# A change to a kernel

A Trainium2 kernel in raw Bass. Each change is traced through the code before it is run; then its result is given, and at the end why.

## The inputs

From the reference program:

~~~python
D_MODEL = 1024
BATCH = 1
SEQ = 128
DEPTH = 2
DEC_BATCH = 1
DEC_SEQ = 128
PAST_LEN = 128
GRID_W = 64
GLA_HEADS = 4
GLA_DK = 64
GLA_DV = 128
GLA_KEY = GLA_HEADS * GLA_DK
GLA_VAL = GLA_HEADS * GLA_DV
GLA_GATE_RANK = 16
GLA_GATE_NORM = 16.0
GLA_CHUNK = 64
CONV_CH = 256
CONV_WIDTH = 31
NA_HEADS = 4
NA_HD = 64
NA_DIM = NA_HEADS * NA_HD
NA_WIN_ROWS = 8
NA_WIN_COLS = 16
NA_QBLOCK = 16
NA_KBLOCK = NA_QBLOCK + NA_WIN_COLS
MIX_WIDTH = GLA_VAL + CONV_CH + NA_DIM
IN_SPLITS = (GLA_KEY, GLA_KEY, GLA_VAL, GLA_VAL, 2 * GLA_GATE_RANK, 2 * CONV_CH, NA_DIM, NA_DIM, NA_DIM)
IN_WIDTH = 2 * GLA_KEY + 2 * GLA_VAL + 2 * GLA_GATE_RANK + 2 * CONV_CH + 3 * NA_DIM
N_EXPERTS = 64
TOP_K = 8
N_GROUPS = 8
TOPK_GROUPS = 4
EXPERT_DIM = 256
SHARED_DIM = 256
ROUTED_SCALE = 2.5
MOE_BLOCK = 128
EPS = 1e-6
kernel_name = 'hybrid_gla_conv_natten_moe_diffusion_step'
~~~

The reference program's inputs, by name, type and shape:

~~~text
x_prompt: float32 [1, 128, 1024]
x_sample: float32 [1, 128, 1024]
state_gla: float32 [1, 2, 2, 4, 64, 128]
cache_na_k: float32 [1, 2, 4, 128, 64]
cache_na_v: float32 [1, 2, 4, 128, 64]
c: float32 [1, 1024]
c_ctx: float32 [1024]
w_ada: float32 [2, 1024, 6144]
b_ada: float32 [2, 6144]
norm_mix: float32 [2, 1024]
norm_ffn: float32 [2, 1024]
w_in: float32 [2, 1024, 2848]
gla_w_gate: float32 [2, 2, 16, 256]
gla_b_gate: float32 [2, 2, 256]
gla_out_norm: float32 [2, 128]
conv_dw: float32 [2, 31, 256]
conv_dw_b: float32 [2, 256]
conv_ln_g: float32 [2, 256]
conv_ln_b: float32 [2, 256]
conv_pw: float32 [2, 256, 256]
na_q_norm: float32 [2, 64]
na_k_norm: float32 [2, 64]
na_rpb: float32 [2, 4, 15, 31]
w_out: float32 [2, 1024, 1024]
router_w: float32 [2, 1024, 64]
router_bias: float32 [2, 64]
exp_w_gate: float32 [2, 64, 1024, 256]
exp_w_up: float32 [2, 64, 1024, 256]
exp_w_down: float32 [2, 64, 256, 1024]
sh_w_gate: float32 [2, 1024, 256]
sh_w_up: float32 [2, 1024, 256]
sh_w_down: float32 [2, 256, 1024]
~~~

## The kernel

This version passes the check below. Parts that the changes do not touch are left out, as marked.

~~~python
import concourse.bass as bass
from concourse import mybir
F32 = mybir.dt.float32
BF16 = mybir.dt.bfloat16
I32 = mybir.dt.int32
ALU = mybir.AluOpType
ACT = mybir.ActivationFunctionType
AX = mybir.AxisListType
P = 128
D = 1024
KT = D // P
DEPTH = 2
STREAMS = 2
HEADS = 4
DK = 64
DV = 128
PAIRS = HEADS // 2
# ... lines 18 to 21 left out
GRID_W = 64
# ... lines 23 to 27 left out
EXPERTS = 64
# ... lines 29 to 35 left out
LEVELS = 7
# ... lines 37 to 44 left out
IN_CHUNKS = [(1536, 544), (2080, 768), (0, 512), (512, 512), (1024, 512)]
I_CONV, I_NAX, I_QK, I_V, I_GG = range(5)
OUT_CHUNKS = 2
PRE_SLOTS = 3
CHUNKS = [("in", I_CONV), ("in", I_NAX), ("ada", 0), ("in", I_QK), ("ada", 1), ("in", I_V), ("ada", 2), ("in", I_GG)]
CHUNKS += [("ada", m) for m in range(3, ADA_CHUNKS)] + [("out", half) for half in range(OUT_CHUNKS)] + [("shared", 0)]
AT = {chunk: n for n, chunk in enumerate(CHUNKS)}
# ... lines 52 to 55 left out
UNITS_IN = [(I_CONV, 0, 2 * RANK, True, None)] + [(I_CONV, 2 * RANK + P * j, P, True, None) for j in range(4)]
# ... lines 57 to 61 left out
LAST_UNIT = [max(u for u, unit in enumerate(UNITS_IN) if unit[0] == c) for c in range(len(IN_CHUNKS))]
PROJ_BANKS = (6, 7)
# ... lines 64 to 69 stand in the diff
          HALVES, FOUR, HALVES, UNEVEN, HALVES, UNEVEN, FOUR, HALVES, HALVES, UNEVEN, HALVES, FOUR]
PASSES = len(WIDTHS)
WIDE = [sum(ws.count(w) for ws in WIDTHS) for w in range(5)]
def placed():
    at = {w: sum(WIDE[w + 1:]) for w in range(1, 5)}
# ... lines 75 to 88 left out
R_DW, R_DWB, R_LNG, R_LNB, R_ON, R_QN, R_KN, R_END = 0, 31, 32, 33, 34, 35, 36, 37
LASTING = """stored const_step x_loaded c_sig c_step y_out c_loaded const_set first_in0 first_in1 first_in2 first_in3
# ... lines 91 to 100 stand in the diff
S_ready X_shown X_kept gu_done silu_done act_done turned turn_kept Y_shown Y_kept scattered left_in left_base left_hot left_G left_Xs
# ... lines 102 to 110 left out
def build(nc, A):
# ... lines 112 to 119 left out
    h = sb("h", [P, STREAMS, D])
    store = sb("store", [P, 5632])
# ... lines 122 to 128 stand in the diff
    nax = work[:, 0:1536].rearrange("p (s n) -> p s n", s=STREAMS)
# ... lines 130 to 132 left out
    kT = mid[:, 512:1024].rearrange("p (a n) -> p a n", a=PAIRS)
    v = mid[:, 1024:2048].rearrange("p (s n) -> p s n", s=STREAMS)
    gg = mid[:, 2048:3072].rearrange("p (s n) -> p s n", s=STREAMS)
    la = mid[:, 3072:4096].rearrange("p (s a n) -> p s a n", s=STREAMS, a=2)
# ... lines 137 to 139 left out
    sm = sb("sm", [P, 256])
    ident = sb("ident", [P, P])
    flip = sb("flip", [P, P])
    pick = sb("pick", [P, 4, STREAMS, P])
    mf = sb("mf", [P, LEVELS + 1, P])
    mb = sb("mb", [P, LEVELS + 1, P])
    suf = sb("suf", [P, 2, P])
# ... lines 147 to 164 left out
    expert_no = sb("expert_no", [P, EXPERTS])
# ... lines 166 to 181 left out
    p0 = arena.take(512).rearrange("p (h k) -> p h k", h=HEADS)
    p1 = arena.take(1024).rearrange("p (h k) -> p h k", h=HEADS)
# ... lines 184 to 190 stand in the diff
    nq = h[:, :, :].rearrange("p s n -> p (s n)")[:, 1024:2048].rearrange("p (s n) -> p s n", s=2)
    E = h[:, :, :].rearrange("p s (l n) -> p s l n", n=P)
    X = hT[:, :, :].rearrange("p k n -> p (k n)").rearrange("p (b l n) -> p b l n", b=2, n=P)
    tm = sb("tm", [P, LEVELS + 1, P])
    hflat = h[:, :, :].rearrange("p s n -> p (s n)")
# ... lines 196 to 199 left out
    acts = kT[:, :, :]
    turn = v[:, 0, :]
# ... lines 202 to 213 stand in the diff
    biased = naf[:, 128:256].rearrange("p (s n) -> p s n", s=2)
# ... lines 215 to 220 left out
    load = naf[0:EXPERTS, 836:900]
# ... lines 222 to 224 left out
    own_load = naf[0:EXPERTS, 1092:1156]
    own_key = naf[0:EXPERTS, 1156:1220]
    keys = naf[0:EXPERTS, 1220:1284]
    order = naf[0:EXPERTS, 1284:1348]
    order_i = route[0:EXPERTS, 192:256].bitcast(mybir.dt.int32)
# ... lines 230 to 233 left out
    ps = nc.alloc_psum_tensor("ps", [P, 8, 512], F32)
    def bank(b, lo=0, hi=512):
        return ps[:, b, lo:hi]
# ... lines 237 to 253 left out
        for kt in range(KT):
# ... lines 255 to 336 left out
    def dma_in(eng, out, in_, sem):
        eng.dma_start(out, in_).then_inc(sem, 16)
    def pre_slot(n):
        return n % PRE_SLOTS
    def pre_loaded(eng, n):
        eng.wait_ge(chunk_in[pre_slot(n)], 16 * (n // PRE_SLOTS + 1))
    def slot_gate_up(slot):
# ... lines 344 to 353 stand in the diff
        return slot_gate_up(slot).rearrange("p (a k n) -> p a k n", a=2, k=KT)[:, :, k, :]
    def down(slot, j, half):
        return slot_down(slot).rearrange("p (j n) -> p j n", j=2)[:, j, 512 * half:512 * (half + 1)]
    def chunk_used(eng, n):
        kind, i = CHUNKS[n]
        if kind == "in":
            eng.wait_ge(s["proj_done"], LAST_UNIT[i] + 1)
# ... lines 361 to 367 stand in the diff
    gate_in = [s["gate_in0"], s["gate_in1"], s["gate_in2"], s["gate_in3"], s["gate_in4"]]
# ... lines 369 to 371 left out
    layer = layers.__enter__()
    following = (layer + 1) % DEPTH
# ... lines 374 to 380 stand in the diff
                slot = ring[:, pre_slot(n), :]
                sem = chunk_in[pre_slot(n)]
                kind, m = CHUNKS[n]
                if kind == "ada":
                    dma_in(sp, ada_weights(pre_slot(n)), ada_columns(layer, ADA_FIRST + m) if m < ADA_LATER else
                           ada_columns(following, m - ADA_LATER), sem)
# ... lines 387 to 399 stand in the diff
                        dma_in(sp, vec[r0:r1, :], A[name][layer], s["small_in"])
# ... lines 401 to 408 left out
                    for dr in range(2):
                        dma_in(sp, wg[RANK * dr:RANK * (dr + 1), 256 * dr:256 * (dr + 1)],
                               A["gla_w_gate"][layer, dr], s["small_in"])
                        dma_in(sp, wg[32:33, 256 * dr:256 * (dr + 1)],
                               A["gla_b_gate"][layer, dr:dr + 1, :], s["small_in"])
                        for e in range(2):
# ... lines 415 to 425 stand in the diff
                            sp.dma_start(
                                biasr[64 * half:64 * (half + 1), hh, :].rearrange("p (r k) -> p r k", k=GRID_W),
                                rpb_window(A["na_rpb"], layer, hh, half)).then_inc(s["attn_in"], 16)
# ... lines 429 to 431 left out
            sp.wait_ge(s["order_ready"], 1)
            def gate_up_free(k):
                slot = expert_slot(k)
# ... lines 435 to 444 left out
            def down_free(k):
                slot = expert_slot(k)
# ... lines 447 to 466 left out
        def rsqrt_dve(link, ss, v, r0, t, r, scale):
            link(nc.vector.tensor_scalar(v, ss, scale, EPS, ALU.mult, ALU.add))
            link(nc.vector.tensor_scalar(r.bitcast(I32), v.bitcast(I32), -0.5, RSQRT_SEED, ALU.mult, ALU.add))
            nc.vector.tensor_scalar(r0, v, -0.5, None, ALU.mult)
            for _ in range(3):
                link(nc.vector.tensor_tensor(t, r, r, ALU.mult))
                link(nc.vector.tensor_tensor(t, t, r0, ALU.mult))
                link(nc.vector.scalar_tensor_tensor(out=r, in0=t, scalar=1.5, in1=r, op0=ALU.add, op1=ALU.mult))
        def numbers(k, part):
            at, n = ((0, 2), (20, 16), (10, 2), (100, 4), (120, 4), (140, 2))[k]
# ... lines 477 to 482 stand in the diff
        def decayed(eng, tt, g):
            st, a, dr = g // 4, g // 2 % 2, g % 2
            eng.wait_ge(s["E_ready"], g + 1)
            if g >= 2:
                eng.wait_ge(s["pair_shown"], 2 * (g - 1))
# ... lines 488 to 496 left out
            last.then_inc(s["X_ready"], 1)
# ... lines 498 to 500 left out
        def _(pe):
            mm = nc.tensor.matmul
            def show(n, st, b):
# ... lines 504 to 524 stand in the diff
                    pe.wait_ge(s["la_ready"], STREAMS)
# ... lines 526 to 534 stand in the diff
                    if u == mine[0]:
                        pre_loaded(pe, AT["in", c])
                    if u >= len(PROJ_BANKS):
                        pe.wait_ge(s["proj_kept"], u - len(PROJ_BANKS) + 1)
                    c0, w, by_channel, st = UNITS_IN[u][1:]
                    cw = IN_CHUNKS[c][1]
# ... lines 541 to 622 left out
            def decays(g):
                st, a, dr = g // 4, g // 2 % 2, g % 2
                if g:
                    pe.wait_ge(s["E_ready"], g)
# ... lines 627 to 630 left out
                last.then_inc(s["decay_shown"], 1)
# ... lines 632 to 649 stand in the diff
                    if st == 0:
                        pe.wait_ge(s["cat_na"], 1)
                    else:
                        pe.wait_ge(s["ada_kept"], ADA_CHUNKS)
                for e in range(2):
                    pe.wait_ge(s["att_ready"], 2 * (g // 2) + e + 1)
                    hh = 2 * a + e
# ... lines 657 to 669 left out
            for e in range(2):
                for a in range(PAIRS):
                    hh, i = 2 * a + e, 2 * e + a
                    c0 = 2 * HEADS * DK + DK * hh
# ... lines 674 to 680 left out
            pe.wait_ge(s["proj_kept"], len(UNITS_IN))
            for g in range(8):
# ... lines 683 to 686 left out
                    decays(g + 2)
# ... lines 688 to 737 stand in the diff
            last.then_inc(s["g2_shown"], 1)
            shared = pre_slot(AT["shared", 0])
# ... lines 740 to 751 left out
            for st in range(STREAMS):
                last = mm(ps[0:EXPERTS, 2, 192:192 + EXPERTS], sel[:, st, :], ones[:, 0:EXPERTS], start=(st == 0),
# ... lines 754 to 759 stand in the diff
                nc.tensor.transpose(ps[0:EXPERTS, 6, P * st2:P * (st2 + 1)], place[:, st2, :], ident[:])
# ... lines 761 to 771 stand in the diff
            shared_gate_up(0, range(3, KT)).then_inc(s["sh_gu"], 1)
# ... lines 773 to 891 left out
        def _(act):
            count = [0]
            def link(ins):
                count[0] += 1
                ins.then_inc(s["act_step"], 1)
# ... lines 897 to 919 stand in the diff
# ... lines 920 to 971 left out
            for st in range(STREAMS):
                act.wait_ge(s["max_ready"], st + 1)
                for e in range(2):
                    for a in range(PAIRS):
# ... lines 976 to 978 left out
                        last = nc.scalar.activation((p0, p1)[st][:, i, :], scores_in, ACT.Exp,
                                                    bias=mx[:, 4 * st + i:4 * st + i + 1],
                                                    accum_out=p_sum[:, 4 * st + i:4 * st + i + 1])
# ... lines 982 to 989 left out
            for g in range(8):
# ... lines 991 to 993 left out
                if g >= 2:
                    act.wait_ge(s["X_ready"], g - 1)
                nc.scalar.activation(E[:, g % 2, :, :], two(0).rearrange("p (l n) -> p l n", n=P), ACT.Exp)\
                  .then_inc(s["E_ready"], 1)
                if g <= ADA_CHUNKS - ADA_GLA:
                    keep_ada(ADA_GLA - 1 + g)
                if g == 1:
                    act.wait_ge(s["pv_shown"], 1)
                    nc.scalar.copy(cat[:, 6:8, :], bank(4).rearrange("p (a n) -> p a n", a=2)).then_inc(s["cat_na"], 1)
                if g == ADA_LATER - ADA_GLA + 1:
                    act.wait_ge(s["ada_kept"], ADA_LATER)
                    load_bias(act, layer, ADA_FIRST, ADA_CHUNKS, s["bias_in"])
# ... lines 1006 to 1040 stand in the diff
                    last = nc.scalar.copy(g2[:, st, 512 * half:512 * (half + 1)], bank(G2_BANKS[2 * st + half]))
# ... lines 1042 to 1047 stand in the diff
            def keep_X(b, half):
# ... lines 1049 to 1052 left out
            for st in range(STREAMS):
                act.wait_ge(s["sh_turned"], st + 1)
                nc.scalar.copy(sh_actT[:, st, :], bank(4 + st, 0, FF)).then_inc(s["sh_kept"], 1)
# ... lines 1056 to 1098 left out
        def _(dve):
            count = [0]
            def link(ins):
                count[0] += 1
                ins.then_inc(s["dve_step"], 1)
                dve.wait_ge(s["dve_step"], count[0])
            tt, ts, stt = nc.vector.tensor_tensor, nc.vector.tensor_scalar, nc.vector.scalar_tensor_tensor
# ... lines 1106 to 1122 stand in the diff
                link(stt(out=z, in0=bank(st), scalar=0.0, in1=z, op0=ALU.min, op1=ALU.subtract))
                ts(z, z, 1.0 / 16.0, None, ALU.mult).then_inc(s["la_ready"], 1)
# ... lines 1125 to 1128 left out
            dve.wait_ge(s["vec_ready"], 1)
# ... lines 1130 to 1140 left out
                    ins.then_inc(s["tap"], 1)
# ... lines 1142 to 1148 stand in the diff
            r = numbers(N_QK, 4)
# ... lines 1150 to 1180 left out
            tt(p1, p1, p_inv[:, 4:8].unsqueeze(2).broadcast_to([P, 4, 2 * P]), ALU.mult).then_inc(s["p_ready"], 1)
            def combine(g):
                st, a, dr = g // 4, g // 2 % 2, g % 2
                n = LEVELS + (dr == 0)
                for e in range(2):
                    dve.wait_ge(s["pair_shown"], 2 * g + e + 1)
                    if st == 1 and dr == 0:
                        dve.wait_ge(s["o_shown"], 2 * a + e + 1)
                    b = (2, 6)[e]
# ... lines 1190 to 1201 stand in the diff
            dve.wait_ge(s["pv_shown"], 1)
# ... lines 1203 to 1213 stand in the diff
                o_copy = hflat[:, 1024 + 512 * st:1536 + 512 * st].rearrange("p (h n) -> p h n", n=DV)
# ... lines 1215 to 1217 left out
                rsqrt_dve(link, *[numbers(N_GLA + st, j) for j in range(5)], 1.0 / DV)
# ... lines 1219 to 1244 stand in the diff
            link(last)
# ... lines 1246 to 1286 left out
            link(tt(keys, own_key, keys, ALU.is_gt))
# ... lines 1288 to 1295 stand in the diff
            link(nc.vector.tensor_reduce(any_left, load, AX.X, ALU.max))
# ... lines 1297 to 1379 left out
        def _(pool):
# ... lines 1381 to 1425 left out
            pool.wait_ge(s["X_ready"], 1)
            for g in range(1, 8):
                decayed(pool, nc.gpsimd.tensor_tensor, g)
            pool.wait_ge(s["st_kept"], 1)
            for dr in range(2):
# ... lines 1431 to 1436 stand in the diff
            pool.sem_clear(per_layer)
    layers.__exit__(None, None, None)
    with nc.Block() as block:
        @block.sync
        def _(sp):
            sp.dma_start(A["y_prompt"][0], x[:, 0, :]).then_inc(s["y_out"], 16)
            sp.dma_start(A["y_sample"][0], x[:, 1, :]).then_inc(s["y_out"], 16)
# ... lines 1444 to 1465 left out
~~~

## The check

Each version is built for the chip and then run in the instruction-level simulator with its race detector on. The run must end, and the outputs must be finite and agree with the reference within bounds. A version can fail by a data race, a semaphore race, a deadlock, NaN or inf, wrong values, a read of memory that it has not written, or a refusal by the build. The simulator fills memory that was never written with NaN and refuses most reads of bytes that still belong to an earlier tile.

## Change 1, to the kernel above

~~~diff
--- before.py
+++ after.py
@@ -64,6 +64,8 @@
 MIX_BANKS = (2, 3, 6, 7)
 STORES = 4
 G2_BANKS = (0, 1, 3, 7)
+G1_BANKS = (4, 5, 0, 1)
+H_BANKS = ((3, 7), (4, 5))
 TILE = 32
 HALVES, UNEVEN, FOUR = (2, 2), (3, 1), (1, 1, 1, 1)
 WIDTHS = [HALVES, FOUR, (4,), UNEVEN, (2, 1, 1), HALVES, FOUR, UNEVEN, HALVES, HALVES, UNEVEN, FOUR, HALVES, UNEVEN,
@@ -91,10 +93,10 @@
 first_done first_kept first_bias""".split()
 SIGNALS = """matrices bias_next small_in vec_in norm_in attn_in shared_in chunk_in0 chunk_in1 chunk_in2
 gate_in0 gate_in1 gate_in2 gate_in3 gate_in4 down_in0 down_in1 down_in2 down_in3 down_in4 act_step dve_step ada_done ada_kept bias_in square_done
-mod_shown h_ready hT_shown hT_ready vec_shown vec_ready proj_done proj_kept z_shown la_log la_ready
+mod_shown mod_ready diag_ready hT_shown hT_ready vec_shown vec_ready proj_done proj_kept z_shown la_log la_ready
 conv_sig tap conv_ready convT_shown ctok_ready convB_shown conv_neg cact_ready pw_shown cat_conv nq_ready
 kco_ready nT_shown nT_ready bias_ready scores_shown max_ready p_exp p_ready pT_shown pT_ready pv_shown cat_na
-decay_shown E_ready X_ready pair_shown masked att_ready o_shown go_ready goT_shown cat_gla st_pre
+decay_shown E_ready X_ready pair_shown masked att_ready o_shown go_ready goT_shown g1_shown g1_kept h_shown h_copied cat_gla st_pre
 st_exp kd_ready st_shown st_kept mix_shown x_mid logits_shown scored g2_shown g2_kept hs1 hs2 hs3 ordered tables_shown
 tables_kept order_shown sorted_shown order_ready
 rest1 rest2 chosen_ready counted places sh_gu sh_silu sh_act sh_turned sh_kept sh_done G_ready
@@ -122,7 +124,8 @@
     ada = store[:, 0:1536].rearrange("p (c n) -> p c n", c=ADA_CHUNKS)
     wr = store[:, 1536:2048].rearrange("p (k e) -> p k e", k=KT)
     wpw = store[:, 2048:2560].rearrange("p (c n) -> p c n", c=2)
-    gbc = store[:, 2560:3584]
+    diag = store[:, 2560:2816].rearrange("p (s n) -> p s n", s=STREAMS)
+    gains = store[0:2 * KT, 2816:2944]
     hT = store[:, 3584:5632].rearrange("p (k n) -> p k n", k=KT)
     slot4_gate_up = store[:, ADA_FIRST * P:ADA_FIRST * P + 2 * KT * FF]
     work = sb("work", [P, 1536 + 5120])
@@ -184,7 +187,6 @@
     kd = arena.take(512).rearrange("p (a n) -> p a n", a=2)
     kco = arena.take(HEADS * DK)
     att = p0.rearrange("p (b e) i -> p b e i", b=2)
-    att2 = p1[:, 0, :]
     qd = p1[:, 2:4, :].rearrange("p b (r i) -> p b r i", r=2)
     assert arena.at <= SLOT
     sq = h[:, :, :].rearrange("p s n -> p (s n)")[:, 0:1024].rearrange("p (s n) -> p s n", s=2)
@@ -202,12 +204,14 @@
     sh_actT = v[:, 0, :].rearrange("p (s n) -> p s n", s=STREAMS)
     hs = mid[:, 2048:5120].bitcast(BF16).rearrange("p (c s k n) -> p c s k n", c=3, s=STREAMS, k=KT)
     X_e = h[:, :, :].rearrange("p s (k n) -> p s k n", k=KT)
+    h_by_k = X_e
     hTf = hT[:, :, :].rearrange("p k n -> p (k n)")
     Y = hTf[:, D:2 * D]
     tmf = tm[:].rearrange("p l n -> p (l n)")
     G = [tmf[:, 128 * b:128 * (b + 1)].bitcast(BF16).rearrange("p (s n) -> p s n", s=STREAMS)
          for b in range(2)]
     S = tmf[:, 384:640].rearrange("p (s n) -> p s n", s=STREAMS)
+    g1 = [tmf[:, 0:512], tmf[:, 512:1024], hflat[:, 1024:1536], hflat[:, 1536:2048]]
     tables = tmf[0:EXPERTS, 0:4 * P].rearrange("p (a n) -> p a n", a=4)
     naf = work[:, 0:1536]
     scores = naf[:, 0:128].rearrange("p (s n) -> p s n", s=2)
@@ -344,10 +348,10 @@
         return ring[:, slot, 0:2 * KT * FF] if slot < RING else slot4_gate_up
     def slot_down(slot):
         return ring[:, slot, 2 * KT * FF:SLOT] if slot < RING else slot4_down
-    def load_gate_up(eng, slot, weights, sem):
+    def load_gate_up(eng, slot, weights, sem, rows="(p k) n -> p k n"):
         for j, w in enumerate(weights):
             dma_in(eng, slot_gate_up(slot)[:, KT * FF * j:KT * FF * (j + 1)].rearrange("p (k n) -> p k n", k=KT),
-                   w.rearrange("(p k) n -> p k n", k=KT), sem)
+                   w.rearrange(rows, k=KT), sem)
     def load_down(eng, slot, w, sem):
         dma_in(eng, slot_down(slot).rearrange("p (j n) -> p j n", j=2), w.rearrange("(p j) n -> p j n", j=2), sem)
     def gate_up(slot, k):
@@ -361,7 +365,7 @@
         elif kind == "ada":
             eng.wait_ge(s["ada_done"], i + 1)
         elif kind == "out":
-            eng.wait_ge(s["mix_shown"], 2 * (i + 1))
+            eng.wait_ge(s["mix_shown"], 3 + i)
         else:
             eng.wait_ge(s["sh_done"], STREAMS)
     chunk_in = [s["chunk_in0"], s["chunk_in1"], s["chunk_in2"]]
@@ -374,7 +378,8 @@
     with nc.Block() as block:
         @block.sync
         def _(sp):
-            dma_in(sp, gbc[:], A["norm_mix"][bass.ds(layer, 1), :].partition_broadcast(P)[:, 0, :], s["norm_in"])
+            for i, name in enumerate(("norm_mix", "norm_ffn")):
+                dma_in(sp, gains[KT * i:KT * (i + 1), :], A[name][layer].rearrange("(k n) -> k n", k=KT), s["norm_in"])
             for n in range(PRE):
                 if n >= PRE_SLOTS:
                     chunk_used(sp, n - PRE_SLOTS)
@@ -387,13 +392,14 @@
                 elif kind == "in":
                     c0, cw = IN_CHUNKS[m]
                     dma_in(sp, slot[:, 0:KT * cw].rearrange("p (k n) -> p k n", k=KT),
-                           A["w_in"][layer, :, c0:c0 + cw].rearrange("(p k) n -> p k n", k=KT), sem)
+                           A["w_in"][layer, :, c0:c0 + cw].rearrange("(k p) n -> p k n", p=P), sem)
                 elif kind == "out":
                     c0 = 512 * m
                     dma_in(sp, slot[:, 0:KT * 512].rearrange("p (k n) -> p k n", k=KT),
                            A["w_out"][layer, :, c0:c0 + 512].rearrange("(k p) n -> p k n", p=P), sem)
                 else:
-                    load_gate_up(sp, pre_slot(n), [A[w][layer] for w in ("sh_w_gate", "sh_w_up")], s["shared_in"])
+                    load_gate_up(sp, pre_slot(n), [A[w][layer] for w in ("sh_w_gate", "sh_w_up")], s["shared_in"],
+                                 "(k p) n -> p k n")
                     load_down(sp, pre_slot(n), A["sh_w_down"][layer], s["shared_in"])
                 if n == 1:
                     for r0, r1, name in ((R_DW, R_DWB, "conv_dw"),):
@@ -415,11 +421,8 @@
                             dma_in(sp, s0[DK * e:DK * (e + 1), dr, e::2, :],
                                    A["state_gla"][0, layer, dr, e::2].rearrange("h d v -> d h v"), s["small_in"])
                     dma_in(sp, wpw[:], A["conv_pw"][layer].rearrange("(c p) n -> p c n", p=P), s["small_in"])
-                    dma_in(sp, wr[:], A["router_w"][layer].rearrange("(p k) n -> p k n", k=KT), s["small_in"])
+                    dma_in(sp, wr[:], A["router_w"][layer].rearrange("(k p) n -> p k n", p=P), s["small_in"])
                     dma_in(sp, rbias[:], A["router_bias"][bass.ds(layer, 1), :].partition_broadcast(P)[:, 0, :], s["small_in"])
-                if (kind, m) == ("in", I_GG):
-                    sp.wait_ge(s["h_ready"], STREAMS)
-                    dma_in(sp, gbc[:], A["norm_ffn"][bass.ds(layer, 1), :].partition_broadcast(P)[:, 0, :], s["norm_in"])
                 if n == PRE_SLOTS:
                     for half in range(2):
                         for hh in range(HEADS):
@@ -477,6 +480,10 @@
             return sm[:, at + n * part:at + n * (part + 1)]
         N_IN, N_QK, N_CONV, N_GLA, N_FFN = 0, 1, 2, 3, 5
         conv_mean = sm[:, 150:152]
+        mod_scale = sm[:, 180:196].rearrange("p (k s) -> p k s", s=STREAMS)
+        mod_shift = sm[:, 196:212].rearrange("p (k s) -> p k s", s=STREAMS)
+        gain = sm[:, 212:228]
+        half_ss = sm[:, 228:232]
         mx = sm[:, 152:160]
         p_sum = sm[:, 160:168]
         p_inv = sm[:, 168:176]
@@ -504,21 +511,20 @@
                 for c in range(4):
                     last = mm(bank(b, P * c, P * (c + 1)), pick[:, c, st, :], ada[:, n, :], start=True, stop=True)
                 return last
-            def modulation(k):
-                for st in range(STREAMS):
-                    for half in range(2):
-                        show(6 * k + 2 + half, st, 4 * st + half)
-                    for half in range(2):
-                        last = show(6 * k + half, st, 4 * st + 2 + half)
-                    last.then_inc(s["mod_shown"], 1)
-            def turn_h(k):
-                for st in range(STREAMS):
-                    pe.wait_ge(s["h_ready"], STREAMS * k + st + 1)
-                    ht = h[:, st, :].rearrange("t (p k) -> t k p", k=KT)
-                    for kt in range(KT):
-                        last = nc.tensor.transpose(bank(4 * st + kt // 4, P * (kt % 4), P * (kt % 4 + 1)),
-                                                   ht[:, kt, :], ident[:])
-                    last.then_inc(s["hT_shown"], 1)
+            def modulation(k, b):
+                if k == 0:
+                    pe.wait_ge(s["norm_in"], 32)
+                    nc.tensor.transpose(bank(b, 32, 32 + 2 * KT), gains, ident[0:2 * KT, 0:2 * KT])
+                for i, n in enumerate((6 * k + 2, 6 * k + 3, 6 * k, 6 * k + 1)):
+                    last = mm(bank(b, 8 * i, 8 * (i + 1)), ada[:, n, :], pick[:, :, :, 0], start=True, stop=True)
+                last.then_inc(s["mod_shown"], 1)
+            def turn_x(k, st):
+                pe.wait_ge(s["diag_ready"], STREAMS * k + st + 1)
+                for kt in range(KT):
+                    last = mm(bank(4 * st + kt // 4, P * (kt % 4), P * (kt % 4 + 1)), x[:, st, P * kt:P * (kt + 1)],
+                              diag[:, st, :], start=True, stop=True)
+                    if kt % 4 == 3:
+                        last.then_inc(s["hT_shown"], 1)
             def ada_step(m):
                 pre_loaded(pe, AT["ada", m])
                 if m == 0:
@@ -526,9 +532,10 @@
                 elif m != ADA_IN:
                     pe.wait_ge(s["ada_kept"], m)
                 ada_product(ada_weights(pre_slot(AT["ada", m])), ada_bank(m)).then_inc(s["ada_done"], 1)
-            modulation(0)
-            turn_h(0)
-            pe.wait_ge(s["hT_ready"], STREAMS)
+            modulation(0, 3)
+            for st in range(STREAMS):
+                turn_x(0, st)
+            pe.wait_ge(s["hT_ready"], 2 * STREAMS)
             def project(c, units=None):
                 mine = [u for u, unit in enumerate(UNITS_IN) if unit[0] == c]
                 for u in mine if units is None else mine[units]:
@@ -632,18 +639,19 @@
             def pairs(g):
                 st, a, dr = g // 4, g // 2 % 2, g % 2
                 pe.wait_ge(s["X_ready"], g + 1)
-                for e in range(2):
-                    if g:
-                        pe.wait_ge(s["masked"], 2 * (g - 1) + e + 1)
-                    r = slice(DK * e, DK * (e + 1))
-                    for lv in range(LEVELS + (dr == 0)):
+                if g:
+                    pe.wait_ge(s["masked"], 2 * g)
+                for lv in range(LEVELS + (dr == 0)):
+                    for e in range(2):
+                        r = slice(DK * e, DK * (e + 1))
                         out = bank((2, 6)[e] + lv // 4, P * (lv % 4), P * (lv % 4 + 1))
                         if lv < LEVELS:
                             last = mm(out, X[r, dr, lv, :], X[r, dr, lv, :], start=True, stop=True)
                         else:
                             last = mm(out, kT[r, a, P * st:P * (st + 1)], qT[r, a, P * st:P * (st + 1)],
                                       start=True, stop=True)
-                    last.then_inc(s["pair_shown"], 1)
+                        if lv == LEVELS - (dr != 0):
+                            last.then_inc(s["pair_shown"], 1)
             def outputs(g):
                 st, a = g // 4, g // 2 % 2
                 if a == 0:
@@ -688,50 +696,71 @@
                 if g % 2 == 0 and g:
                     outputs(g - 1)
             outputs(7)
-            pe.wait_ge(s["masked"], 16)
+            pe.wait_ge(s["E_ready"], 8)
             for a in range(PAIRS):
-                nc.tensor.transpose(bank(2, P * a, P * (a + 1)), kT[:, a, 0:P], ident[:])
+                nc.tensor.transpose(bank(0, P * a, P * (a + 1)), kT[:, a, 0:P], ident[:])
             for dr in range(2):
-                last = mm(bank(3, 256 * dr, 256 * (dr + 1)), suf[:, dr, :], la[:, 0, dr, :], start=True, stop=True)
+                last = mm(bank(1, 256 * dr, 256 * (dr + 1)), suf[:, dr, :], la[:, 0, dr, :], start=True, stop=True)
             last.then_inc(s["st_pre"], 1)
-            pe.wait_ge(s["kd_ready"], 1)
-            for dr in range(2):
-                for hh in range(HEADS):
-                    last = mm(ps[0:DK, 6 + dr, DV * hh:DV * (hh + 1)], kd[:, dr, DK * hh:DK * (hh + 1)],
-                              v[:, 0, DV * hh:DV * (hh + 1)], start=True, stop=True)
-            last.then_inc(s["st_shown"], 1)
             def mix(half, st, tiles):
                 w = ada_weights(pre_slot(AT["out", half]))
                 for kt in tiles:
                     last = mm(bank(MIX_BANKS[2 * half + st]), cat[:, kt, P * st:P * (st + 1)], w[:, kt, :],
                               start=(kt == HEADS), stop=(kt == HEADS - 1))
                 return last
-            for half in range(2):
-                pre_loaded(pe, AT["out", half])
-                if half == 1:
-                    pe.wait_ge(s["st_kept"], 1)
-                for st in range(STREAMS):
-                    mix(half, st, range(HEADS, KT))
+            pe.wait_ge(s["masked"], 16)
+            pe.wait_ge(s["cat_conv"], 1)
+            pe.wait_ge(s["cat_na"], 1)
+            pre_loaded(pe, AT["out", 0])
+            for st in range(STREAMS):
+                mix(0, st, range(HEADS, KT))
+            pe.wait_ge(s["kd_ready"], 1)
+            for dr in range(2):
+                for hh in range(HEADS):
+                    last = mm(ps[0:DK, dr, DV * hh:DV * (hh + 1)], kd[:, dr, DK * hh:DK * (hh + 1)],
+                              v[:, 0, DV * hh:DV * (hh + 1)], start=True, stop=True)
+            last.then_inc(s["st_shown"], 1)
+            pre_loaded(pe, AT["out", 1])
+            for st in range(STREAMS):
+                mix(1, st, range(HEADS, KT))
+            pe.wait_ge(s["st_kept"], 1)
             for st in range(STREAMS):
                 pe.wait_ge(s["go_ready"], st + 1)
                 for hh in range(HEADS):
                     last = nc.tensor.transpose(bank(st, P * hh, P * (hh + 1)), gg[:, st, P * hh:P * (hh + 1)], ident[:])
                 last.then_inc(s["goT_shown"], 1)
             pe.wait_ge(s["bias_in"], 64)
-            pe.wait_ge(s["cat_gla"], STREAMS)
+            for st in range(STREAMS):
+                for half in range(2):
+                    if st == 1:
+                        pe.wait_ge(s["cat_gla"], half + 1)
+                    show(4 + half, st, G1_BANKS[2 * st + half]).then_inc(s["g1_shown"], 1)
             for half in range(2):
-                for st in range(STREAMS):
-                    show(4 + half, st, (4, 5, 0, 1)[2 * half + st])
-                    mix(half, st, range(HEADS)).then_inc(s["mix_shown"], 1)
-            pe.wait_ge(s["x_mid"], 4)
-            modulation(1)
-            turn_h(1)
-            pe.wait_ge(s["hT_ready"], 2 * STREAMS)
-            for st in range(STREAMS):
+                mix(half, 0, range(HEADS)).then_inc(s["mix_shown"], 1)
+            pe.wait_ge(s["g1_kept"], 1)
+            modulation(1, G1_BANKS[0])
+            for half in range(2):
+                mix(half, 1, range(HEADS)).then_inc(s["mix_shown"], 1)
+            def logits(st):
+                pe.wait_ge(s["hT_ready"], 2 * STREAMS + 2 * (st + 1))
                 for kt in range(KT):
                     last = mm(bank(2 + 4 * st, 0, EXPERTS), hT[:, kt, P * st:P * (st + 1)], wr[:, kt, :],
                               start=(kt == 0), stop=(kt == KT - 1))
                 last.then_inc(s["logits_shown"], 1)
+            def turn_back(st):
+                for kt in range(KT):
+                    last = nc.tensor.transpose(bank(H_BANKS[st][kt // 4], P * (kt % 4), P * (kt % 4 + 1)),
+                                               hT[:, kt, P * st:P * (st + 1)], ident[:])
+                last.then_inc(s["h_shown"], 1)
+            pe.wait_ge(s["g1_kept"], 4)
+            turn_x(1, 0)
+            logits(0)
+            pe.wait_ge(s["mod_ready"], 2)
+            turn_x(1, 1)
+            turn_back(0)
+            logits(1)
+            turn_back(1)
+            pe.wait_ge(s["h_copied"], 1)
             for st in range(STREAMS):
                 for half in range(2):
                     last = show(10 + half, st, G2_BANKS[2 * st + half])
@@ -754,6 +783,7 @@
                           stop=(st == STREAMS - 1))
             last.then_inc(s["counted"], 1)
             pe.wait_ge(s["shared_in"], 48)
+            pe.wait_ge(s["h_copied"], STREAMS)
             shared_gate_up(0, range(0, 3))
             pe.wait_ge(s["ordered"], 1)
             for st2 in range(STREAMS):
@@ -761,11 +791,11 @@
                 last = nc.tensor.transpose(ps[0:EXPERTS, 6, P * (2 + st2):P * (3 + st2)],
                                            gate[:, st2, :], ident[:])
             last.then_inc(s["tables_shown"], 1)
-            pe.wait_ge(s["g2_kept"], 1)
-            mm(ps[0:EXPERTS, 3, 0:EXPERTS], expert_no[0:EXPERTS, :], order, start=True, stop=True)
-            mm(ps[0:EXPERTS, 3, EXPERTS:2 * EXPERTS], own_load, order, start=True, stop=True)\
+            mm(ps[0:EXPERTS, 2, 256:256 + EXPERTS], expert_no[0:EXPERTS, :], order, start=True, stop=True)
+            mm(ps[0:EXPERTS, 2, 320:320 + EXPERTS], own_load, order, start=True, stop=True)\
                 .then_inc(s["order_shown"], 1)
             pe.wait_ge(s["tables_kept"], 1)
+            pe.wait_ge(s["g2_kept"], 1)
             for a in range(4):
                 last = mm(bank(7, EXPERTS * a, EXPERTS * (a + 1)), tables[:, a, :], order, start=True, stop=True)
             last.then_inc(s["sorted_shown"], 1)
@@ -897,23 +927,23 @@
                 act.wait_ge(s["act_step"], count[0])
             def two(b):
                 return ps[:, b:b + 2, :].rearrange("p b n -> p (b n)")
-            def squares(k):
-                for st in range(STREAMS):
-                    if k == N_FFN:
-                        act.wait_ge(s["x_mid"], 3 + st)
-                    last = nc.scalar.activation(h[:, st, :], x[:, st, :], ACT.Square,
-                                                accum_out=numbers(k, 0)[:, st:st + 1])
-                last.then_inc(s["square_done"], 1)
-            def keep_hT(k):
-                for st in range(STREAMS):
-                    act.wait_ge(s["hT_shown"], STREAMS * k + st + 1)
-                    nc.scalar.copy(hT[:, :, P * st:P * (st + 1)], two(4 * st).rearrange("p (k n) -> p k n", n=P))\
-                      .then_inc(s["hT_ready"], 1)
-            squares(0)
+            def keep_hT(k, st):
+                act.wait_ge(s["hT_shown"], 2 * (STREAMS * k + st) + 1)
+                act.wait_ge(s["mod_ready"], k + 1)
+                for kt in range(KT // 2):
+                    last = nc.scalar.activation(hT[:, kt, P * st:P * (st + 1)], bank(4 * st, P * kt, P * (kt + 1)),
+                                                ACT.Identity, scale=mod_scale[:, kt, st:st + 1],
+                                                bias=mod_shift[:, kt, st:st + 1])
+                last.then_inc(s["hT_ready"], 1)
+            for st in range(STREAMS):
+                last = nc.scalar.activation(hTf[:, D * st:D * (st + 1)], x[:, st, :], ACT.Square,
+                                            accum_out=numbers(N_IN, 0)[:, st:st + 1])
+            last.then_inc(s["square_done"], 1)
             def keep_ada(m):
                 act.wait_ge(s["ada_done"], m + 1)
                 nc.scalar.copy(ada[:, (ADA_FIRST + m) % ADA_CHUNKS, :], ada_bank(m)).then_inc(s["ada_kept"], 1)
-            keep_hT(0)
+            for st in range(STREAMS):
+                keep_hT(0, st)
             def kept(u):
                 c, c0, w, by_channel, st = UNITS_IN[u]
                 act.wait_ge(s["proj_done"], u + 1)
@@ -1006,35 +1036,54 @@
             act.wait_ge(s["ada_kept"], ADA_CHUNKS)
             load_bias(act, following, 0, ADA_FIRST, s["bias_next"])
             act.wait_ge(s["st_pre"], 1)
-            nc.scalar.activation(kd.rearrange("p a n -> p (a n)"), bank(3), ACT.Exp).then_inc(s["st_exp"], 1)
+            nc.scalar.activation(kd.rearrange("p a n -> p (a n)"), bank(1), ACT.Exp).then_inc(s["st_exp"], 1)
             act.wait_ge(s["st_shown"], 1)
             act.wait_ge(s["X_ready"], 8)
-            nc.scalar.copy(hflat[0:DK, 0:1024], ps[0:DK, 6:8, :].rearrange("p b n -> p (b n)")).then_inc(s["st_kept"], 1)
+            nc.scalar.copy(hflat[0:DK, 0:1024], ps[0:DK, 0:2, :].rearrange("p b n -> p (b n)")).then_inc(s["st_kept"], 1)
             for st in range(STREAMS):
                 act.wait_ge(s["goT_shown"], st + 1)
                 nc.scalar.mul(cat[:, 0:4, P * st:P * (st + 1)], bank(st).rearrange("p (k n) -> p k n", n=P),
                               vecT[:, 0, R_ON:R_ON + 1]).then_inc(s["cat_gla"], 1)
+            act.wait_ge(s["go_ready"], STREAMS)
+            for u in range(4):
+                act.wait_ge(s["g1_shown"], u + 1)
+                nc.scalar.copy(g1[u], bank(G1_BANKS[u])).then_inc(s["g1_kept"], 1)
             act.wait_ge(s["bias_next"], 64)
+            def squares(st, half):
+                act.wait_ge(s["x_mid"], 2 * st + half + 1)
+                u = 2 * st + half
+                nc.scalar.activation(hTf[:, 512 * u:512 * (u + 1)], x[:, st, 512 * half:512 * (half + 1)], ACT.Square,
+                                     accum_out=half_ss[:, u:u + 1]).then_inc(s["square_done"], 1)
+            for half in range(2):
+                squares(0, half)
+            squares(1, 0)
+            keep_hT(1, 0)
+            squares(1, 1)
+            keep_hT(1, 1)
             act.wait_ge(s["stored"], layer * (16 * STORES) + 16 * STORES)
-            squares(N_FFN)
-            def split_h(part, st):
-                return nc.scalar.copy(hs[:, part, st], h[:, st, :].rearrange("t (n k) -> t k n", k=KT))
-            for st in range(STREAMS):
-                act.wait_ge(s["h_ready"], STREAMS + st + 1)
-                split_h(0, st).then_inc(s["hs1"], 1)
-                act.wait_ge(s["hT_shown"], STREAMS + st + 1)
-                nc.scalar.copy(hT[:, :, P * st:P * (st + 1)], two(4 * st).rearrange("p (k n) -> p k n", n=P))\
-                  .then_inc(s["hT_ready"], 1)
-            for st in range(STREAMS):
-                act.wait_ge(s["rest1"], st + 1)
-                split_h(1, st).then_inc(s["hs2"], 1)
-            for st in range(STREAMS):
+            def score(st):
                 act.wait_ge(s["logits_shown"], st + 1)
                 nc.scalar.activation(scores[:, st, :], bank(2 + 4 * st, 0, EXPERTS), ACT.Sigmoid)\
                   .then_inc(s["scored"], 1)
-            for st in range(STREAMS):
-                act.wait_ge(s["rest2"], st + 1)
-                split_h(2, st).then_inc(s["hs3"], 1)
+            def copy_h(st):
+                act.wait_ge(s["h_shown"], st + 1)
+                for half in range(2):
+                    last = nc.scalar.copy(h_by_k[:, st, :, 64 * half:64 * (half + 1)],
+                                          bank(H_BANKS[st][half]).rearrange("t (n k) -> t k n", k=KT))
+                last.then_inc(s["h_copied"], 1)
+            def split_h(part, st):
+                return nc.scalar.copy(hs[:, part, st], h_by_k[:, st])
+            score(0)
+            copy_h(0)
+            score(1)
+            act.wait_ge(s["h_copied"], 1)
+            split_h(0, 0).then_inc(s["hs1"], 1)
+            copy_h(1)
+            act.wait_ge(s["h_copied"], 2)
+            split_h(0, 1).then_inc(s["hs1"], 1)
+            for st in range(STREAMS):
+                act.wait_ge(s["rest1"], st + 1)
+                split_h(1, st).then_inc(s["hs2"], 1)
             act.wait_ge(s["g2_shown"], 1)
             for st in range(STREAMS):
                 for half in range(2):
@@ -1042,6 +1091,9 @@
             last.then_inc(s["g2_kept"], 1)
             act.wait_ge(s["tables_shown"], 1)
             nc.scalar.copy(tables, ps[0:EXPERTS, 6, :].rearrange("p (a n) -> p a n", a=4)).then_inc(s["tables_kept"], 1)
+            for st in range(STREAMS):
+                act.wait_ge(s["rest2"], st + 1)
+                split_h(2, st).then_inc(s["hs3"], 1)
             for st in range(STREAMS):
                 act.wait_ge(s["sh_gu"], st + 1)
                 nc.scalar.activation(silu[:, st, :], bank(4 + st, 0, FF), ACT.Silu).then_inc(s["sh_silu"], 1)
@@ -1106,17 +1158,31 @@
             def two(b):
                 return ps[:, b:b + 2, :].rearrange("p b n -> p (b n)")
             tmflat = tm[:].rearrange("p l n -> p (l n)")
-            def modulate(k, norm):
-                dve.wait_ge(s["square_done"], k + 1)
-                rsqrt_dve(link, *[numbers(norm, j) for j in range(5)], 1.0 / D)
-                dve.wait_ge(s["norm_in"], 16 * (k + 1))
-                for st in range(STREAMS):
-                    dve.wait_ge(s["mod_shown"], STREAMS * k + st + 1)
-                    link(stt(out=tmflat, in0=two(4 * st), scalar=1.0, in1=gbc[:], op0=ALU.add, op1=ALU.mult))
-                    link(stt(out=h[:, st, :], in0=x[:, st, :], scalar=numbers(norm, 4)[:, st:st + 1], in1=tmflat,
-                             op0=ALU.mult, op1=ALU.mult))
-                    tt(h[:, st, :], h[:, st, :], two(4 * st + 2), ALU.add).then_inc(s["h_ready"], 1)
-            modulate(0, N_IN)
+            def scale_shift(k, b):
+                dve.wait_ge(s["mod_shown"], k + 1)
+                if k == 0:
+                    link(nc.vector.tensor_copy(gain, bank(b, 32, 32 + 2 * KT)))
+                shown = bank(b, 0, 32).rearrange("p (a k s) -> p a k s", a=2, s=STREAMS)
+                stt(out=mod_scale, in0=shown[:, 0], scalar=1.0,
+                    in1=gain[:, KT * k:KT * (k + 1)].unsqueeze(2).broadcast_to([P, KT, STREAMS]), op0=ALU.add, op1=ALU.mult)
+                nc.vector.tensor_copy(mod_shift, shown[:, 1]).then_inc(s["mod_ready"], 1)
+            def diagonal(st, r):
+                ts(diag[:, st, :], ident[:], r, None, ALU.mult).then_inc(s["diag_ready"], 1)
+            def keep_hT(k, st):
+                dve.wait_ge(s["hT_shown"], 2 * (STREAMS * k + st) + 2)
+                dve.wait_ge(s["mod_ready"], k + 1)
+                for kt in range(KT // 2, KT):
+                    at = P * (kt - KT // 2)
+                    last = ts(hT[:, kt, P * st:P * (st + 1)], bank(4 * st + 1, at, at + P), mod_scale[:, kt, st:st + 1],
+                              mod_shift[:, kt, st:st + 1], ALU.mult, ALU.add)
+                last.then_inc(s["hT_ready"], 1)
+            dve.wait_ge(s["square_done"], 1)
+            rsqrt_dve(link, *[numbers(N_IN, j) for j in range(5)], 1.0 / D)
+            for st in range(STREAMS):
+                diagonal(st, numbers(N_IN, 4)[:, st:st + 1])
+            scale_shift(0, 3)
+            for st in range(STREAMS):
+                keep_hT(0, st)
             for st in range(STREAMS):
                 dve.wait_ge(s["la_log"], st + 1)
                 z = la[:, st, :, :].rearrange("p a n -> p (a n)")
@@ -1142,7 +1208,6 @@
             dve.wait_ge(s["tap"], 2 * TAPS)
             nc.vector.memset(sm[:, 176:177], 0.0).then_inc(s["conv_ready"], 1)
             dve.wait_ge(s["proj_kept"], LAST_UNIT[I_NAX] + 1)
-            dve.wait_ge(s["hT_ready"], STREAMS)
             link(tt(sq, nax[:, :, 0:512], nax[:, :, 0:512], ALU.mult))
             link(nc.vector.tensor_reduce(numbers(N_QK, 0), sq.rearrange("p s (g d) -> p (s g) d", d=DK), AX.X, ALU.add))
             rsqrt_dve(link, *[numbers(N_QK, j) for j in range(5)], 1.0 / DK)
@@ -1190,12 +1255,13 @@
                     tt(tm[:, 0:n, :], two(b).rearrange("p (l n) -> p l n", n=P)[:, 0:n, :],
                        (maskf, maskb)[dr][:, 0:n, :], ALU.mult).then_inc(s["masked"], 1)
                     dve.wait_ge(s["masked"], 2 * g + e + 1)
-                    levels = tm[:, 0:n, :].rearrange("p l n -> p n l")
+                    link(tt(tm[:, 0:n - 4, :], tm[:, 0:n - 4, :], tm[:, 4:n, :], ALU.add))
+                    link(tt(tm[:, 0:2, :], tm[:, 0:2, :], tm[:, 2:4, :], ALU.add))
                     if dr == 0:
-                        link(nc.vector.tensor_reduce(att[:, a, e, :], levels, AX.X, ALU.add))
+                        link(tt(att[:, a, e, :], tm[:, 0, :], tm[:, 1, :], ALU.add))
                     else:
-                        link(nc.vector.tensor_reduce(att2[:, 0:P], levels, AX.X, ALU.add))
-                        tt(att[:, a, e, :], att[:, a, e, :], att2[:, 0:P], ALU.add).then_inc(s["att_ready"], 1)
+                        link(tt(tm[:, 0, :], tm[:, 0, :], tm[:, 1, :], ALU.add))
+                        tt(att[:, a, e, :], att[:, a, e, :], tm[:, 0, :], ALU.add).then_inc(s["att_ready"], 1)
                         dve.wait_ge(s["att_ready"], 2 * (g // 2) + e + 1)
             dve.wait_ge(s["proj_done"], len(UNITS_IN))
             decayed(dve, tt, 0)
@@ -1203,11 +1269,12 @@
             dve.wait_ge(s["matrices"], 1)
             for g in range(8):
                 combine(g)
-            dve.wait_ge(s["st_exp"], 1)
-            for dr in range(2):
-                last = tt(kd[:, dr, :], kd[:, dr, :], bank(2, 0, 256), ALU.mult)
-            last.then_inc(s["kd_ready"], 1)
-            for st in range(STREAMS):
+            for st in range(STREAMS):
+                if st == 1:
+                    dve.wait_ge(s["st_exp"], 1)
+                    for dr in range(2):
+                        last = tt(kd[:, dr, :], kd[:, dr, :], bank(0, 0, 256), ALU.mult)
+                    last.then_inc(s["kd_ready"], 1)
                 dve.wait_ge(s["o_shown"], 4 * (st + 1))
                 o = bank(4 + st).rearrange("p (h n) -> p h n", n=DV)
                 t4 = tm[:, 4 * st:4 * (st + 1), :]
@@ -1219,26 +1286,28 @@
                 link(tt(t4, o_copy, numbers(N_GLA + st, 4).unsqueeze(2).broadcast_to([P, HEADS, DV]), ALU.mult))
                 g4 = gg[:, st, :].rearrange("p (h n) -> p h n", n=DV)
                 tt(g4, g4, t4, ALU.mult).then_inc(s["go_ready"], 1)
-            dve.wait_ge(s["go_ready"], STREAMS)
+            def mixed(st, half):
+                u = 2 * st + half
+                dve.wait_ge(s["g1_kept"], u + 1)
+                dve.wait_ge(s["mix_shown"], u + 1)
+                link(tt(g1[u], g1[u], bank(MIX_BANKS[2 * half + st]), ALU.mult))
+                xs = x[:, st, 512 * half:512 * (half + 1)]
+                tt(xs, xs, g1[u], ALU.add).then_inc(s["x_mid"], 1)
+            def inverse_root(st):
+                dve.wait_ge(s["square_done"], 1 + 2 * (st + 1))
+                n = [numbers(N_FFN, j)[:, st:st + 1] for j in range(5)]
+                link(tt(n[0], half_ss[:, 2 * st:2 * st + 1], half_ss[:, 2 * st + 1:2 * st + 2], ALU.add))
+                rsqrt_dve(link, *n, 1.0 / D)
+                diagonal(st, n[4])
             for half in range(2):
-                for st in range(STREAMS):
-                    u = 2 * half + st
-                    dve.wait_ge(s["mix_shown"], u + 1)
-                    t = tmflat[:, 512 * (u % 2):512 * (u % 2 + 1)]
-                    nc.vector.tensor_copy(t, bank((4, 5, 0, 1)[u])).then_inc(s["dve_step"], 1)
-                    count[0] += 1
-                    dve.wait_ge(s["dve_step"], count[0])
-                    link(tt(t, t, bank(MIX_BANKS[u]), ALU.mult))
-                    xs = x[:, st, 512 * half:512 * (half + 1)]
-                    tt(xs, xs, t, ALU.add).then_inc(s["x_mid"], 1)
-            dve.wait_ge(s["x_mid"], 4)
-            modulate(1, N_FFN)
-            for part, kept, left in ((0, "hs1", "rest1"), (1, "hs2", "rest2")):
-                for st in range(STREAMS):
-                    dve.wait_ge(s["hT_shown"], STREAMS + st + 1)
-                    dve.wait_ge(s[kept], st + 1)
-                    h_st = h[:, st, :].rearrange("t (n k) -> t k n", k=KT)
-                    tt(h_st, h_st, hs[:, part, st], ALU.subtract).then_inc(s[left], 1)
+                mixed(0, half)
+            scale_shift(1, G1_BANKS[0])
+            inverse_root(0)
+            for half in range(2):
+                mixed(1, half)
+            keep_hT(1, 0)
+            inverse_root(1)
+            keep_hT(1, 1)
             dve.wait_ge(s["scored"], STREAMS)
             for st in range(STREAMS):
                 last = tt(biased[:, st, :], scores[:, st, :], rbias[:], ALU.add)
@@ -1288,8 +1357,8 @@
             link(nc.vector.tensor_reduce(load_rank, keys, AX.X, ALU.add))
             ts(order, wanted[0:EXPERTS, 0:EXPERTS], load_rank, None, ALU.is_equal).then_inc(s["ordered"], 1)
             dve.wait_ge(s["order_shown"], 1)
-            nc.vector.tensor_copy(order_i, ps[0:EXPERTS, 3, 0:EXPERTS]).then_inc(s["order_ready"], 1)
-            link(nc.vector.tensor_copy(load, ps[0:EXPERTS, 3, EXPERTS:2 * EXPERTS]))
+            nc.vector.tensor_copy(order_i, ps[0:EXPERTS, 2, 256:256 + EXPERTS]).then_inc(s["order_ready"], 1)
+            link(nc.vector.tensor_copy(load, ps[0:EXPERTS, 2, 320:320 + EXPERTS]))
             link(tt(load, load, caps[0:EXPERTS, :], ALU.subtract))
             link(ts(load, load, 0.0, None, ALU.max))
             nc.vector.tensor_copy(left_i, load)
@@ -1431,6 +1500,13 @@
                 dma_in(pool, A["new_state_gla"][0, layer, dr].rearrange("h d v -> d h v"),
                        hflat[0:DK, 512 * dr:512 * (dr + 1)].rearrange("p (h v) -> p h v", h=HEADS), s["stored"])
             pool.wait_ge(s["stored"], layer * (16 * STORES) + 16 * STORES)
+            for part, kept, left in ((0, "hs1", "rest1"), (1, "hs2", "rest2")):
+                for st in range(STREAMS):
+                    pool.wait_ge(s[kept], st + 1)
+                    if part:
+                        pool.wait_ge(s["rest1"], st + 1)
+                    nc.gpsimd.tensor_tensor(h_by_k[:, st], h_by_k[:, st], hs[:, part, st], ALU.subtract)\
+                      .then_inc(s[left], 1)
     with nc.Block() as block:
         @block.gpsimd
         def _(pool):
~~~

### Trace

1. Hunks in order.
 - Constants: `G1_BANKS`, `H_BANKS`.
 - Signals: `h_ready` goes; `mod_ready`, `diag_ready`, `g1_shown/kept`, `h_shown/copied` arrive.
 - Store: `gbc` becomes `diag` (2560:2816) and `gains` (16 rows, 2816:2944). `att2` goes, and `h_by_k` and `g1` appear.
 - SP: weight rows become `(k p)`, norm gains are loaded once, and the "out" slot release becomes `3 + i`.
 - `sm` 180:232 gets new names.
 - PE: `modulation` writes 32 columns, `turn_x` multiplies x by a diagonal, `pairs` is interleaved, the state work moves to banks 0/1, mix is by stream, and logits and `turn_back` are new.
 - ACT and DVE: `keep_hT` is shared, squares go to `hTf`, g1 copies are added, and reduces become adds.
 - Order product moves from bank 3 to bank 2. Pool subtracts the rests.

2. `pairs` counts. For dr=0, `range(8)` ends at lv=7 and `LEVELS - 0` is 7. For dr=1, `range(7)` ends at 6 and `LEVELS - 1` is 6. Each g thus increments `pair_shown` twice, e=0 then e=1, matching `2 * g + e + 1`. While DVE reads banks 2,3 for e=0, PE's last product goes to 6/7. The wait `masked >= 2*g` holds all four banks before the next g.

3. Sum by adds. With n=8, planes 0:4 += 4:8, 0:2 += 2:4, then 0+1. With n=7, 0:3 += 4:7 leaves plane 3 intact, and 0:2 += 2:4 takes it in. All seven planes are counted once, and every step is linked.

4. State work in banks 0/1. `E_ready >= 8` means the last ACT read of `two(0)` is done. ACT exponentiates bank 1, DVE waits `st_exp` and multiplies by bank 0, and PE waits `kd_ready` before writing banks 0/1. ACT copies them out, and `st_kept` gates the go transposes. Which bank `ada_bank` names is left out.

5. Does `o_copy` for st=0, now ahead of the `st_exp` wait, overwrite E[:,1] (hflat 1024:2048) while Pool reads it? `combine(7)` waits `pair_shown` 16, which PE reaches only after `X_ready` 8. The order is transitive through PE, so this is closed.

6. g1. `g1[0..1]` are tm and `g1[2..3]` are hflat 1024:2048, both scratch of the go step. ACT has `act.wait_ge(s["go_ready"], STREAMS)` before the first copy. PE shows u=2,3 into banks 0,1 only after `cat_gla` 1 and 2, when ACT has read those banks. `modulation(1, 4)` waits `g1_kept` 1. These hold.

7. Modulation layout. Chunks 6k+2, 6k+3, 6k, 6k+1 at 8 columns each, (c, st), give 32 columns. `a=2, k, s` reads scale then shift. `gains` transposes [16,128] to [128,16] at columns 32:48. The wait on `norm_in` 32 matches two loads.

8. Waiting cycles around the second norm.
 - DVE runs mixed(0,0), mixed(0,1) and scale_shift, and then `inverse_root(0)` waits `square_done` 3.
 - ACT gives 1 at the start, then squares(0,0) and (0,1) give 3, and neither needs more than `x_mid` 2.
 - ACT squares(1,0) needs `x_mid` 3, which comes after `inverse_root(0)`.
 - PE `turn_x(1,0)` needs `diag_ready` 3 and `g1_kept` 4.
 - `inverse_root(1)` needs `square_done` 5, given by squares(1,1), which follows ACT's `keep_hT(1,0)`; that needs `hT_shown` 5.
 - No cycle is found.

9. Where do the squares land? `nc.scalar.activation(hTf[:, 512 * u:512 * (u + 1)], ...)` with u = 2*st+half. `hT` is 2048 columns seen as [8, 256], so hT[:, kt, 0:128] is hTf 256*kt to 256*kt+128.
 - u=0,1: columns 0:1024, kt 0..3. They are finished before `square_done` 3, hence before diag, `turn_x` and the keeps.
 - u=2: columns 1024:1536, kt 4,5.
 - u=3: columns 1536:2048, kt 6,7.

10. DVE's `keep_hT(1, 0)` writes `hT[:, kt, 0:128]` for kt 4..7: columns 1024:1152, 1280:1408, 1536:1664 and 1792:1920. These lie within the targets of u=2 and u=3. Is it ordered with ACT's squares(1,1)?
 - ACT's side: `squares(1, 1)` waits `x_mid >= 4` and follows its own `keep_hT(1, 0)`, which waits `hT_shown` 5 and `mod_ready` 2.
 - DVE's side: after issuing the add that gives `x_mid` 4, it waits `hT_shown` 6 and `mod_ready` 2, then writes. `square_done` 5 is waited only later, in `inverse_root(1)`.
 - `hT_shown` 6 depends on PE's `diag_ready` 3 and `g1_kept` 4, and neither covers square number 4 or 5. ACT's square does not wait on the DVE half of `hT_ready`.
 - Both start from `x_mid` 4 and write kt 6,7 on different engines with nothing between them. The engines run in parallel and are ordered only by semaphores, as the Trainium skill's architecture page says.

11. Does squares(1,0) (u=2) fare better? It waits `x_mid` 3. DVE's later keep waits on nothing that follows this square: `square_done` 4 is never required before it. PE's chain uses only square 3. So kt 4,5 is unordered too, although in time the square probably finishes first.

12. Consequence if it is not flagged: squares of x could replace modulated values in kt 6,7 of stream 0, which `logits(0)` and `turn_back(0)` read. `logits(0)` waits `hT_ready` 6, which also does not cover squares(1,1), so PE's reads of those columns race with the same write.

13. Remaining places. `h_copied`, `hs1`, `rest1` and `hs2` chain Pool's subtraction correctly per stream, and `stored` precedes `copy_h(0)`. `turn_back(0)` uses banks 3,7 after `diag_ready` 4, when mixed(1,1) has read 7. `turn_back(1)` uses banks 4,5 after `hT_ready` 8. "out" release: mix_shown 3 and 4 are the stream-1 halves, right for slots 2 and 0. The first norm's squares into `hTf` are covered by `square_done` 1 before any diagonal.

14. Weighing: the overlap on hT columns 1536:1664 and 1792:1920 between ACT's squares(1,1) and DVE's `keep_hT(1, 0)` exists on every schedule in both layers, with no ordering chain. A race detector should report it in the first layer, before any value comparison. The printed lines show no earlier deadlock or build refusal. The forecast is a data race.

Verdict before the run: it fails with a data race (chance of passing: 4 in 100).

### Result

The version failed with a data race.

~~~text
RaceCondition: Single-core race (core 0)
WRITE(store) without proper synchronization with prior op WRITE(store) which is Activation instruction #100, but this WRITE is only synchronized with Activation instructions through #99.
Prior Instruction I-6531 : ACT Activation wait:S[x_mid]>=3 out=[dt.float32@store_set+4608:[[5632, 128], [1, 512]], dt.float32@sm_set+230:[[256, 128], [1, 1]]] in=[dt.float32@x_set+1024:[[2048, 128], [1, 512]], 0, 1, 0] func=ActivationFunctionType.Square  update:S[square_done]++1
Current Instruction I-7512 : DVE TensorScalarPtr wait:S[mod_ready]>=2 out=[dt.float32@store_set+4608:[[5632, 128], [1, 128]]] in=[dt.float32@ps_set+512:[[4096, 128], [1, 128]], dt.float32@sm_set+188:[[256, 128], [1, 1]], dt.float32@sm_set+204:[[256, 128], [1, 1]]] op0=AluOpType.mult reverse0=False op1=AluOpType.add reverse1=False apply_transpose=False is_tensor_scalar_addr=False is_scalar_tensor_tensor=False is_tensor_tensor_scan=False negate_second_output=False 
~~~

## Trying a fix

Step 11 found this pair: `wait:S[x_mid]>=3`, 4608 - 3584 = 1024 and I-6531's `sm` 230 name squares(1,0); I-7512 is DVE's `keep_hT(1, 0)` at kt 4. Moving `inverse_root(1)` first puts its `square_done` 5 wait ahead, covering step 10's squares(1,1) too.

~~~diff
--- before.py
+++ after.py
@@ -1306,6 +1306,6 @@
             for half in range(2):
                 mixed(1, half)
+            inverse_root(1)
             keep_hT(1, 0)
-            inverse_root(1)
             keep_hT(1, 1)
             dve.wait_ge(s["scored"], STREAMS)
~~~

Both stream-1 squares now finish before DVE writes `hT`, and `logits(0)` inherits the order through `hT_ready` 6. The new wait closes no cycle: ACT reaches square 5 after `hT_shown` 5, which needs only `diag_ready` 3 and `g1_kept` 4, and `x_mid` 4 is already given. Counts and space stay the same. A later fault in the router or expert hand-over, hidden so far, remains the main risk; passing is likelier. Chance of passing: 77 in 100.

The patched version passed the check.

The pass confirms the order given by the moved `inverse_root(1)`; the patched version was not run on a chip. It cures the fault for kt 4,5 and kt 6,7 alike. It gives up one overlap: DVE's `keep_hT(1, 0)` now follows ACT's own half, because `squares(1, 1)` stands behind that half. ACT's `squares(1, 1)` could be moved ahead of it (not run). "Needs only" is too narrow: PE also passes `bias_in` 64 first.

## Why change 1 failed

The deciding rule is on the Trainium skill's architecture page: engines run in parallel and only semaphores order them. A wait for an earlier count of `square_done` therefore says nothing about a later square.

The kernel before the change squared into `h`. DVE's `modulate` overwrote those squares only after the `square_done` count that follows both streams' squares, and the printed code has ACT alone copying the transposed `h` into `hT`.

A chip can be harmed: in the failing version squares(1,1) can land over modulated columns that `logits(0)` and `turn_back(0)` read (not run).

The trace in hindsight. The verdict before the run was right. Steps 9 to 11 decided it: the column map, the missing `square_done` wait, and "kt 4,5 is unordered too". Step 14 put the u=3 overlap, "columns 1536:1664 and 1792:1920", in front as what the detector should report; the reported write is at 1024:1152, which DVE reaches first. As a statement of what is unordered, step 14 holds; its choice of the first report does not. The patched version passes, which settles for the simulator the doubts closed in steps 5, 6, 8 and 13. Step 4 left `ada_bank` open because its line is left out.

To carry over. When a discarded output is parked in a buffer that a second engine now helps to fill, check for each slice that the second engine's write is ordered after that very write, by a wait of its own or by a chain of waits through other engines. A wait for an earlier count of the same semaphore does not give that order.
